# A change to a kernel

A Trainium2 kernel in raw Bass. Each change is traced through the code before it is run; then its result is given, and at the end why.

## The inputs

From the reference program:

~~~python
D_MODEL = 1024
BATCH = 1
SEQ = 1024
DEPTH = 2
GRID_W = 64
CTX_LEN = 256
EPS = 1e-6
F_GROUPS = 4
F_GDIM = 64
F_WIDTH = F_GROUPS * F_GDIM
NA_HEADS = 8
HEAD_DIM = 64
NA_WIDTH = NA_HEADS * HEAD_DIM
NA_WIN_R = 8
NA_WIN_C = 16
ATTN_SCALE = HEAD_DIM ** -0.5
ROPE_BASE = 10000.0
ROPE_HALF = HEAD_DIM // 2
ROPE_PER_AXIS = HEAD_DIM // 4
CONV_WIDTH = 256
CONV_K = 3
N_BRANCH = 3
COL_F = 0
COL_Q = COL_F + F_WIDTH
COL_K = COL_Q + NA_WIDTH
COL_V = COL_K + NA_WIDTH
COL_CX = COL_V + NA_WIDTH
COL_CB = COL_CX + CONV_WIDTH
COL_CC = COL_CB + CONV_WIDTH
COL_G = COL_CC + CONV_WIDTH
IN_WIDTH = COL_G + N_BRANCH * D_MODEL
N_EXPERTS = 16
N_GROUPS = 4
EXPERTS_PER_GROUP = N_EXPERTS // N_GROUPS
TOPK_GROUPS = 1
TOP_K = 2
D_EXPERT = 512
MOE_BLOCK = 128
kernel_name = 'hybrid_fourier_na_conv_grouped_moe_dit'
_drawn_inputs = setup_inputs
def setup_inputs(seed: int = 0) -> dict:
    key = jax.random.key(seed)
    ks = jax.random.split(key, 24)
    D = D_MODEL
    def nrm(k, shape, scale):
        return jax.random.normal(k, shape, jnp.float32) * scale
    return {
        'x': nrm(ks[0], (BATCH, SEQ, D), 1.0),
        'c': nrm(ks[1], (BATCH, D), 1.0),
        'ctx': nrm(ks[2], (BATCH, CTX_LEN, D), 1.0),
        'c_ctx': nrm(ks[3], (D,), 1.0),
        'ada_w': nrm(ks[4], (DEPTH, D, 6 * D), 0.5 * D ** -0.5),
        'ada_b': nrm(ks[5], (DEPTH, 6 * D), 0.02),
        'norm1_g': 1.0 + nrm(ks[6], (DEPTH, D), 0.05),
        'w_in': nrm(ks[7], (DEPTH, D, IN_WIDTH), D ** -0.5),
        'qn_g': 1.0 + nrm(ks[8], (DEPTH, HEAD_DIM), 0.05),
        'kn_g': 1.0 + nrm(ks[9], (DEPTH, HEAD_DIM), 0.05),
        'rpb': nrm(ks[10], (DEPTH, NA_HEADS, 2 * NA_WIN_R - 1, 2 * NA_WIN_C - 1), 0.2),
        'conv_w': nrm(ks[11], (DEPTH, CONV_K, CONV_WIDTH), CONV_K ** -0.5),
        'w_f': nrm(ks[12], (DEPTH, F_WIDTH, D), F_WIDTH ** -0.5),
        'w_na': nrm(ks[13], (DEPTH, NA_WIDTH, D), NA_WIDTH ** -0.5),
        'w_cv': nrm(ks[14], (DEPTH, CONV_WIDTH, D), CONV_WIDTH ** -0.5),
        'w_o': nrm(ks[15], (DEPTH, D, D), D ** -0.5),
        'norm2_g': 1.0 + nrm(ks[16], (DEPTH, D), 0.05),
        'router_w': nrm(ks[17], (D, N_EXPERTS), D ** -0.5),
        'router_b': nrm(ks[18], (N_EXPERTS,), 0.01),
        'w1': nrm(ks[19], (DEPTH, N_EXPERTS, D, D_EXPERT), D ** -0.5),
        'w3': nrm(ks[20], (DEPTH, N_EXPERTS, D, D_EXPERT), D ** -0.5),
        'w2': nrm(ks[21], (DEPTH, N_EXPERTS, D_EXPERT, D), D_EXPERT ** -0.5),
    }
def setup_inputs(seed=0):
    import zlib
    import numpy as np
    out = dict(_drawn_inputs(seed))
    spreads = {}
    factors = {'qn_g': 5.909, 'kn_g': 5.512, 'rpb': 6.499}
    for name, (base, spread) in spreads.items():
        noise = np.random.default_rng([zlib.crc32(name.encode()), seed]).standard_normal(out[name].shape)
        drawn = base * np.exp(spread * noise) if base else spread * noise
        out[name] = __import__('jax').numpy.asarray(drawn.astype(out[name].dtype))
    for name, factor in factors.items():
        out[name] = (out[name] * factor).astype(out[name].dtype)
    return out
~~~

## The kernel

This version passes the check below. Parts that the changes do not touch are left out, as marked.

~~~python
import concourse.bass as bass
from concourse import mybir
from contextlib import ExitStack
import numpy as np
F32 = mybir.dt.float32
F32R = mybir.dt.float32r
I32 = mybir.dt.int32
ALU = mybir.AluOpType
ACT = mybir.ActivationFunctionType
AX = mybir.AxisListType
P = 128
D = 1024
# ... lines 13 to 77 left out
def hybrid_backbone(nc, a, out):
    with ExitStack() as es:
# ... lines 80 to 113 left out
        names = {"stage": 0, "used": 0, "pool": 0}
        def sem(name):
            n = names["used"]
            names["used"] += 1
# ... lines 118 to 152 left out
        for n, (stage, args) in enumerate(stages):
            names.update(stage=n, used=0)
# ... lines 155 to 161 left out
PLAN_USED = 96
# ... lines 163 to 185 left out
def apart(eng, passed):
    eng.sem_inc(passed, 1)
# ... lines 188 to 249 left out
def arrive_and_project(s, layer, last):
# ... lines 251 to 290 left out
        rows = [(v, 1, h) for v in (2, 0, 1) for h in range(2)]
    NR = len(rows)
    row_bank = [0, 1, 2, 3] + ([0, 1, 2, 3] if layer == 0 else [6, 7])
    def wait_rows(eng, v, w, halves=2):
        if layer == 0:
            eng.wait_ge((s_gain, s_bc)[v], 2 * w + halves)
        elif w:
            eng.wait_ge(s_bc, rows.index((v, w, 1)) + 1)
    s_w = [sem(f"w_in_{'FQKV'[c]}_loaded") for c in range(4)]
    s_x, s_st = {t: sem(f"x_loaded_{t}") for t in range(NTX if layer else 0, NT)}, [sem(f"stored_{i}") for i in range(4)]
    s_trig, s_tab, s_mm, s_free, s_vc = sem("trig_loaded"), sem("tables"), sem("row_product"), sem("f_rows"), \
        sem("v_rows")
    s_sq, s_ss, s_rt, s_ri, s_xr = sem("q_squared"), sem("q_sums"), sem("q_root"), sem("q_rinv"), sem("q_scaled")
    s_rot, s_sin, s_res = sem("q_rot"), sem("q_sin"), sem("qk_rows")
    s_whi, s_wlo = sem("weights_hi"), sem("weights_lo")
    s_b, s_bc = sem("norm_rows"), sem("norm_rows_copied")
    s_x2, s_xroot, s_rstd, s_a, s_xn = sem("x_squared"), sem("x_root"), sem("x_rstd"), sem("x_scaled"), sem("x_normed")
    s_turn, s_hi, s_lo, s_ahead = sem("turned"), sem("hi"), sem("lo"), [sem(f"conv_weights_loaded_{j}") for j in range(2)]
    s_chi, s_clo = sem("conv_weights_hi"), sem("conv_weights_lo")
    s_first = s["conv_first"] = s["lasting_sem"]("first_conv_product")
    craw = conv_weights(s)
    chi, clo = conv_parts(s)
    if layer == 0:
        weights = [place(a, KD, 512) for a in (raw_at[Q], hi_at[Q], hi_at[V], A_X + 4 * D)]
        s_ada = [sem(f"ada_w_loaded_{i}") for i in range(FIRST_CHUNKS)]
        s_vec, s_small, s_silu, s_eps = sem("vectors_loaded"), sem("small_loaded"), sem("silu_done"), sem("eps_set")
        s_zero, s_bias, s_prod, s_part, s_part2, s_gain = sem("partials_cleared"), sem("ada_bias_loaded"), \
            sem("mod_product"), sem("partials_copied"), sem("partials_copied_too"), sem("gain_rows")
    else:
        s_y, s_go = [sem(f"y_loaded_{t}") for t in range(5)], sem("adds_passed")
        s_gy, s_up, s_xst = sem("gated_by_g2"), sem("x_updated"), [sem(f"x_stored_{i}") for i in range(4)]
    def load_weights(sp, c):
# ... lines 323 to 329 stand in the diff
            if layer == 0:
                def load_x(t):
                    rows = s["a"]["x"][0][t * P:(t + 1) * P] if t < NTX else \
                        s["a"]["ctx"][0][(t - NTX) * P:(t - NTX + 1) * P]
                    sp.dma_start(X[:, t], rows).then_inc(s_x[t], 16)
                def load_ada(i):
                    sp.dma_start(weights[i], s["a"]["ada_w"][0, (2, 3, 0, 1)[i]]).then_inc(s_ada[i], 16)
                sp.dma_start(vec[:], s["a"]["vectors"]).then_inc(s_vec, 16)
                load_ada(0)
                load_ada(1)
                load_x(0)
                load_ada(2)
                load_ada(3)
                load_weights(sp, F)
                load_x(1)
                load_weights(sp, V)
                for t in range(2, NT):
                    load_x(t)
                    if t == 6:
                        sp.dma_start(trig, s["a"]["trig"]).then_inc(s_trig, 16)
                sp.wait_ge(s_prod, FIRST_CHUNKS)
                load_weights(sp, Q)
            else:
                used = sp.value_load(s["plan"][0:1, PLAN_USED:PLAN_USED + 1], min_val=1, max_val=48)
                sp.wait_ge(s["y_added"], used // 2 * 32 + 48)
                apart(sp, s_go)
                for t in range(NT):
                    if t >= 5:
                        sp.wait_ge(s_y[t % 5], 16)
                    sp.dma_start(XN[:, t], s["acc"][t * P:(t + 1) * P]).then_inc(s_y[t % 5], 16)
                    if t == 3:
                        for q in range(NTX, NT):
# ... lines 362 to 769 left out
    return mm
def conv_branch(s, layer, last):
    nc, sem, place, vec, banks = s["nc"], s["sem"], s["place"], s["vec"], s["banks"]
    part = s["part"]
    HI, LO, YC = part(A_H, NT, KD, P), part(A_X, NT, KD, P), place(A_YC, 2, TOK)
    W = 3 * P
    wb = conv_weights(s)
    whi, wlo = conv_parts(s)
    s_first = s["conv_first"]
    s_cos = s["cosine_first"] = s["lasting_sem"]("first_cosine_product")
    U = place(A_U, NT, F_WIDTH)
    at = A_ATT + 4096 + 512
    UW = TOK + 4
    u = place(at, UW)
    xc = [place(at + UW + i * 512, 512) for i in range(2)]
    y = place(A_R + 4 * KD * W + 4096, TOK)
    spans = [(0, 512, 1), (512, 512, 1)] + ([] if last else [(1024, 256, 3)])
    work = [(j, sp) for j in range(2) for sp in spans]
    ada_at = {}
    if layer == 0:
        ada = Modulations(s, FIRST_CHUNKS, CONV_CHUNKS, [place(A_ATT, KD, 512)],
                          place(A_ATT + 4096, 512))
        ada_at = {3 + i * 3 * len(work) // CONV_CHUNKS: i for i in range(CONV_CHUNKS)}
    segs = [(0, SEQ, 0)] + ([] if last else [(SEQ, CTX, SEQ + 2)])
    s_ahead, s_sine, s_fold = sem("cosines_loaded"), sem("sines_loaded"), sem("rows_folded")
    s_whi, s_wlo, s_mm, s_zero = sem("weights_hi"), sem("weights_lo"), sem("conv_product"), sem("conv_zeros")
    s_x, s_g, s_u, s_y = sem("conv_x"), sem("conv_gate"), sem("conv_u"), sem("conv_y")
    NW = len(spans)
    def load_cosines(sp):
        sp.dma_start(cosines(s), s["a"]["dft"][0]).then_inc(s_ahead, 16)
    def multiplied(eng, n, q):
        if n:
# ... lines 802 to 808 stand in the diff
            if layer == 0:
                for i in range(CONV_CHUNKS):
                    ada.load(sp, i)
            if layer:
                load_cosines(sp)
            sp.wait_ge(s_mm, 3 * NW - 3)
            sp.dma_start(sines(s), s["a"]["dft"][1]).then_inc(s_sine, 16)
            if layer == 0:
                sp.wait_ge(ada.product, CONV_CHUNKS)
                load_cosines(sp)
            sp.wait_ge(s_ahead, 16)
            sp.wait_ge(s_sine, 16)
        @block.tensor
        def _(pe):
            turn = None
            for n, (j, (t0, tn, _)) in enumerate(work):
                if n == 0:
                    continue
                if n >= 2:
                    pe.wait_ge(s_g, n - 1)
                    pe.wait_ge(s_u, n - 1)
                for q in range(3):
                    cols = slice(q * P, (q + 1) * P)
                    for k in range(KD):
                        if n == NW and q == 0:
                            pe.wait_ge(s_whi, k + 1)
                            pe.wait_ge(s_wlo, k + 1)
                        mm = split_product(pe, by_tile(banks[3 * (n % 2) + q][:, 0:tn]), (whi[j][:, k, cols], wlo[j][:, k, cols]),
                                           (tiles_of(HI, k, t0, tn), tiles_of(LO, k, t0, tn)), k == 0, k == KD - 1)
                    mm.then_inc(s_mm, 1)
                    if turn is not None:
                        ada.turn(pe, turn)
# ... lines 841 to 851 left out
        def _(act):
            for k in range(KD):
                act.activation(whi[1][:, k], wb[:, 1, k], ACT.Copy).then_inc(s_whi, 1)
            for n, (j, (t0, tn, _)) in enumerate(work):
# ... lines 856 to 860 left out
                act.activation(YC[:, j, t0:t0 + tn], banks[3 * (n % 2) + 1][:, 0:tn], ACT.Copy).then_inc(s_g, 1)
            act.wait_ge(s_g, len(work))
        @block.vector
        def _(dve):
# ... lines 865 to 881 left out
            for n, (j, (t0, tn, off)) in enumerate(work):
# ... lines 883 to 898 left out
                dve.wait_ge(s_u, n + 1)
                for t0, tn, off in segs:
                    w = [vec[:, V_CONV + layer * 6 + j * 3 + i:V_CONV + layer * 6 + j * 3 + i + 1] for i in range(3)]
                    yy = y[:, t0:t0 + tn]
                    if done.n:
                        dve.wait_ge(s_y, done.now())
                    done.up(dve.tensor_scalar(yy, u[:, off:off + tn], w[0], None, ALU.mult))
                    for i in (1, 2):
                        dve.wait_ge(s_y, done.now())
                        done.up(dve.scalar_tensor_tensor(yy, u[:, off + i:off + i + tn], w[i], yy,
                                                         ALU.mult, ALU.add))
                    dve.wait_ge(s_y, done.now())
                    dve.wait_ge(s_g, n + 1)
                    done.up(dve.tensor_tensor(YC[:, j, t0:t0 + tn], yy, YC[:, j, t0:t0 + tn], ALU.mult))
            if layer == 0:
                dve.wait_ge(ada.kept, CONV_CHUNKS)
            dve.wait_ge(s_y, done.now())
def fourier_branch(s, layer, last):
    nc, sem, place, banks = s["nc"], s["sem"], s["place"], s["banks"]
    U, FT = place(A_U, NT, F_WIDTH), place(A_FT, 2, TOK)
    H = SEQ // 2
    at = A_R
    at += 8192
    small = place(at, 4, P)
    dctx = place(at + 512, 2, 2, CTX)
    ab = place(at + 1536, 4, 512)
    s_qk = sem("attention_inputs_loaded")
    NL = 1 + NTX + (0 if last else 1) + 2
    at = A_R + 16384
    odd = [place(at + i * H, H) for i in range(2)]
    mid = place(at + 2 * H, 2)
    alt = place(at + 2 * H + 8, 2)
# ... lines 931 to 937 stand in the diff
            consts = s["a"]["consts"]
            sp.dma_start(small, consts[:, C_DFT:C_DFT + 4 * P].rearrange("p (a b) -> p a b", b=P)).then_inc(s_small, 16)
            sp.dma_start(alt, consts[:, C_ALT:C_ALT + 2]).then_inc(s_small, 16)
            sp.dma_start(dctx, consts[:, C_DCTX:C_DCTX + 4 * CTX].rearrange("p (a b c) -> p a b c", b=2, c=CTX))\
                .then_inc(s_small, 16)
            load_queries_and_keys(s, sp, 0, last, s_qk, s_qk)
            load_bias_rows(s, sp, layer, 0, 0, s_qk)
            sp.wait_ge(s_qk, 16 * NL)
        @block.tensor
        def _(pe):
            def over_tokens(bank, n, ct, tiles, rhs):
                for m, t in enumerate(tiles):
                    mm = pe.matmul(banks[bank][:, 0:n], U[:, t, ct * P:(ct + 1) * P], rhs(m), start=m == 0,
                                   stop=m == len(tiles) - 1)
                mm.then_inc(s_mm, 1)
            for ct in range(2):
                half_spectrum(s, pe, banks[2 + ct], ct, sines(s)).then_inc(s_mm, 1)
            pe.wait_ge(s_small, 48)
            for ct in range(2):
                for t in range(FOLD2):
                    mm = pe.matmul(banks[ct][:, 0:1], folded_rows(s)[0][:, t, ct * P:(ct + 1) * P], alt[:, 0:1],
                                   start=t == 0, stop=t == FOLD2 - 1)
                mm.then_inc(s_mm, 1)
                pe.wait_ge(s_ab, 6 + 2 * ct)
                for w in range(2):
                    mm = pe.matmul(banks[4 + 2 * ct + w][:, 0:H], small[:, w, :], ab[:, 2 * w + ct, :], start=True,
                                   stop=True)
                mm.then_inc(s_fm, 1)
            pe.wait_ge(s_mid, 2)
            pe.matmul(banks[3][:, 0:2], small[:, 0, :], mid, start=True, stop=True).then_inc(s_fm, 1)
            if not last:
                for w in range(2):
# ... lines 970 to 1033 left out
    to = attention_inputs(s)[2][(pair * 6 + k) % 3]
# ... lines 1035 to 1037 left out
def attention(s, layer, last):
# ... lines 1039 to 1061 left out
    for pair in range(PAIRS):
        if pair == 0:
            steps += [("turn", 0, 0), ("turn", 0, 1)]
        for j in range(PER):
            steps.append(("tile", pair * PER + j, 0))
            if j in (4, 5) and pair + 1 < PAIRS:
                steps.append(("turn", pair + 1, j - 4))
    load_of = [0, 1, 1, 2, 3, 4, 4, 5]
    last_user = [0, 2, 3, 4, 6, 7]
    s_zero, s_q, s_k = sem("bias_zeros"), sem("q_loaded"), sem("k_loaded")
    s_v = [sem(f"v_loaded_{b}") for b in range(2)]
    s_bias = [sem(f"bias_loaded_{i}") for i in range(3)]
    s_kt, s_qc, s_kc = sem("qk_turned"), sem("q_copied"), sem("k_copied")
    s_sc, s_bi, s_nm = sem("scores"), sem("biased"), sem("neg_max")
    s_pr, s_ri = sem("probs"), sem("inverse_sums")
    s_t = [sem(f"probs_turned_{i}") for i in range(3)]
    s_c = [sem(f"turned_copied_{i}") for i in range(3)]
    s_pv, s_at, s_ahead = sem("weighted"), sem("normalised"), sem("gate_weights_loaded")
    NQD = NB + (0 if last else 1)
    def local(n):
        return tiles[n][1] < NB
    def groups_of(n, h):
        pair, j = tiles[n]
        ctx = [VC[pair % 2][:, m, h * 64:(h + 1) * 64] for m in range(2)]
        if not local(n):
            return ctx
        rb, cb = divmod(j, 4)
        near = [VW[pair % 2][:, cb * 4 + rb + g, h * 64:(h + 1) * 64] for g in range(3)]
        return near + ctx if h == 0 else ctx + near
    def turned(n, h, m):
        b = pt[n % 2]
# ... lines 1093 to 1099 stand in the diff
            def load_qk(pair):
                sp.wait_ge(s_kt, 4 * pair)
                load_queries_and_keys(s, sp, pair, last, s_q, s_k)
            def load_v(pair, w):
                b, cols = pair % 2, slice(pair * P, (pair + 1) * P)
                if w == 0:
                    if pair >= 2:
                        sp.wait_ge(s_pv, (pair - 1) * PER)
                    sp.dma_start(VC[b], s["v_rows"][SEQ:TOK, cols].rearrange("(t p) d -> p t d", p=P))\
                        .then_inc(s_v[b], 16)
                grid = s["v_rows"][0:SEQ, cols].rearrange("(r c) d -> r c d", c=GRID_W)
                for g in range(4):
                    sp.dma_start(VW[b][:, 4 * w + g], grid[4 * g:4 * g + 4, KEY_C0[w]:KEY_C0[w] + KEY_C])\
                        .then_inc(s_v[b], 16)
            def load_bias(pair, k):
                n = pair * 6 + k
                if n >= 3:
                    was = n - 3
                    sp.wait_ge(s_bi, 2 * ((was // 6) * PER + last_user[was % 6] + 1))
                load_bias_rows(s, sp, layer, pair, k, s_bias[n % 3])
            sp.sem_inc(s_q, 16 * NQD)
            sp.sem_inc(s_k, 16)
            sp.sem_inc(s_bias[0], 32)
            load_bias(0, 1)
            for w in range(4):
                load_v(0, w)
            load_bias(0, 2)
            for pair in range(PAIRS):
                more = pair + 1 < PAIRS
                for k in range(6):
                    if pair or k >= 3:
# ... lines 1131 to 1367 left out
def gates_and_merge(s, layer, last):
# ... lines 1369 to 1399 left out
    zeros = place(ARENA - D, D)
    ada = layer == 0
    pieces = [place(A_R + 6 * TOK + b * D, 2, 512) for b in range(2)]
    sums = place(at + 2048, 2, 512)
    totals = place(at + 2048 + D, 2, 4)
    ada_w = s["a"]["ada_w"].rearrange("l c p k n -> (l c) p k n")
    mods = s["mod"][:].rearrange("p l c w -> p (l c) w")
    gains2 = place(at + 2048 + D + 8, DEPTH, KD, 2)
    if ada:
        s_g2n, s_rt, s_rc, s_rs = sem("gains2"), sem("mod_rows_out"), sem("mod_rows_read"), sem("mod_rows_stored")
        s_pl = [sem(f"ada_w_loaded_{b}") for b in range(2)]
        s_ac, s_sum, s_keep, s_tot = sem("ada_sums"), sem("mod_rows_turned"), sem("mod_kept"), sem("mod_columns")
    U = 3 * NS
    work = [(q, span) for q in range(3) for span in range(NS)]
    def high(q, k):
        return src_hi[0][:, k] if q == 0 else src_hi[1][k // 2][:, k % 2]
    def pairs_of(x):
        return x.rearrange("p (a b) n -> p a (b n)", b=2)
    def first_ada(i, b, q):
        return i * 3 + (3 * b + q + FIRST_CHUNKS + CONV_CHUNKS)
    def ada_steps(i, b, q, n):
        return i * 48 + (48 * b + 16 * q + n + 1)
    def chunks(eng, body, between=None, late=None):
        with eng.Fori(0, KD - 3, 2) as i:
            for b in range(2):
                body(i, b, False, ada)
        if between is not None:
            between()
        body(KD - 2, 0, False, False)
        if late is not None:
            late()
        body(KD - 2, 1, True, False)
# ... lines 1432 to 1438 stand in the diff
            sp.sem_inc(s_w[0], 16)
            sp.sem_inc(s_w[2], 16)
            load_gate_weights(s, sp, layer, 0, 1, s_w[1])
            with sp.Fori(1, KD, 1) as i:
                for q in range(3):
                    sp.wait_ge(s_bm, i * U + (q + 1) * NS)
                    load_gate_weights(s, sp, layer, i, q, s_w[q])
            if ada:
                sp.wait_ge(s_rc, 2)
                sp.dma_start(s["mod_rows"].rearrange("l w (c p) -> c (l w) p", p=P),
                             sums[0:2 * KD, 0].rearrange("c (m p) -> c m p", p=P)).then_inc(s_rs, 16)
                sp.dma_start(s["gain_rows"].rearrange("m (c p) -> c m p", p=P),
                             sums[0:KD, 1].rearrange("c (m p) -> c m p", p=P)).then_inc(s_rs, 16)
            sp.wait_ge(s_zero, 1)
            if last:
                sp.dma_start(s["out"][0, TOK:TOK + P], zeros).then_inc(s_fill, 16)
            else:
                sp.dma_start(s["acc"].rearrange("(p a) d -> p a d", p=P),
                             zeros.unsqueeze(1).broadcast_to([P, TOK // P + 1, D])).then_inc(s_fill, 16)
            sp.dma_start(s["h2_rows"][TOK:TOK + P], zeros).then_inc(s_fill, 16)
            if ada:
                sp.wait_ge(s_rs, 32)
            sp.wait_ge(s_bm, KD * U + 2 * NS)
            sp.dma_start(place(A_ATT, KD, 512), s["a"]["w_o"][layer, 0]).then_inc(s_wo, 16)
            sp.wait_ge(s_wo, 16)
            sp.wait_ge(s_fill, 32)
        @block.tensor
        def _(pe):
            pe.sem_inc(s_bm, U)
            def body(i, b, final, modulate):
                for n, (q, span) in enumerate(work):
                    t0, tn = spans[span]
# ... lines 1471 to 1638 left out
        def _(pool):
# ... lines 1640 to 1643 left out
            def body(i, b, final, modulate):
                for n, (q, span) in enumerate(work):
# ... lines 1646 to 1652 left out
                    apart(pool, s_pool)
# ... lines 1654 to 1661 left out
def mix_and_route(s, layer, last):
    nc, sem, place, vec, mod, banks, part = (s[k] for k in ("nc", "sem", "place", "vec", "mod", "banks", "part"))
    NQ = NTX if last else NT
# ... lines 1665 to 1689 left out
        free[0] += (size + 7) // 8 * 8
        return place(at, *dims)
    S, M, OH = ([cell(*dims) for _ in range(2)] for dims in ((2, EXP), (2, EXP), (2, 2 * EXP)))
    MS = [cell(EXP) for _ in range(2)]
    SB, T1, T2 = cell(2, EXP), cell(2, EXP), cell(2, 2 * EXP)
    hi, both, top, mark = cell(8, 2), cell(8, 2), cell(8), cell(8)
    one, wd, fd = cell(2), cell(2, 2), cell(2, 2)
    sq, root, rstd, sqh = cell(NT), cell(NT), cell(NT), cell(4)
    nb, acc, nbr, cmp, cols, before = cell(8), cell(EXP), cell(EXP), cell(EXP), cell(8), cell(EXP)
    parts = [cell(P) for _ in range(2)]
    info, infof = s["info"], s["info"][:].bitcast(F32)
    dest, plan = s["dest"], s["plan"]
    s_w = [sem(f"w_o_loaded_{i}") for i in range(2)]
    s_xl, s_xst, s_hst = ([sem(f"{name}_{i}") for i in range(3)] for name in ("x_loaded", "x_stored", "h2_stored"))
    s_ld, s_init = sem("constants_loaded"), sem("slots_emptied")
    s_whi, s_wlo, s_mhi, s_mlo = sem("weights_hi"), sem("weights_lo"), sem("merged_hi"), sem("merged_lo")
    s_g1, s_rows, s_one = [sem(f"g1_rows_{w}") for w in range(2)], [sem(f"norm_rows_{w}") for w in range(2)], sem("ones")
    s_mm, s_t, s_x = sem("out_product"), sem("gated_out"), sem("x_updated")
    s_sq, s_rt, s_r, s_a, s_h2 = sem("squares2"), sem("root2"), sem("rstd2"), sem("rows_scaled2"), sem("h2_ready")
    s_half = sem("half_square")
    s_tn, s_tc, s_lg, s_sg = sem("h2_turned"), sem("h2_turned_copied"), sem("logits"), sem("router_scores")
    s_c, s_m, s_wt = sem("routing_step"), sem("chosen"), sem("weights_known")
    s_ms = sem("chosen_before")
    s_pt, s_ptc = sem("logit_parts"), sem("logit_parts_copied")
    s_pp, s_rk, s_dest = sem("ranks"), sem("ranks_read"), sem("slots_known")
    s_cnt, s_nb, s_up, s_cols, s_row = sem("counts"), sem("blocks"), sem("blocks_upto"), sem("plan_columns"), \
        sem("plan_rows")
    s_sent, s_zero, s_w1 = s["pool_dma_sem"]("tokens_sent"), sem("no_tokens_before"), sem("w1_loaded")
    w13 = place(A_W13, 2, 2 * KD, DE)
    w2 = place(A_W13 + 32768, 2, DE // P, D)[:, 0]
    s_w0, s_w2 = sem("w13_loaded"), sem("w2_loaded")
    def order(t, h):
# ... lines 1722 to 1728 stand in the diff
            def load_x(t):
                rows = s["x_rows"][t * P:(t + 1) * P]
                if layer == 0:
                    rows = s["a"]["x"][0][t * P:(t + 1) * P] if t < NTX else \
                        s["a"]["ctx"][0][(t - NTX) * P:(t - NTX + 1) * P]
                sp.dma_start(X[t % 3], rows).then_inc(s_xl[t % 3], 16)
            def load_rows(w):
                row = s["mod_rows"][layer, w:w + 1]
                sp.dma_start(g1[:, w], row[:, 0:D].broadcast_to([P, D])).then_inc(s_g1[w], 16)
                sp.dma_start(mul[:, w], s["gain_rows"][2 * layer + w:2 * layer + w + 1].broadcast_to([P, D]))\
                    .then_inc(s_rows[w], 16)
                sp.dma_start(add[:, w], row[:, D:2 * D].broadcast_to([P, D])).then_inc(s_rows[w], 16)
            load_x(0)
            for i in range(2):
                rows = slice(4 * i, 4 * i + 4)
                sp.dma_start(wo[1][:, rows], s["a"]["w_o"][layer, 1, :, rows]).then_inc(s_w[i], 16)
            load_rows(0)
            load_x(1)
            load_x(2)
            sp.dma_start(rw, s["a"]["router_w"]).then_inc(s_ld, 16)
            sp.dma_start(rt, s["a"]["routing"]).then_inc(s_ld, 16)
            sp.dma_start(info[:].rearrange("p t j c -> p (t j c)"), s["a"]["info_rows"]).then_inc(s_ld, 16)
            sp.dma_start(s["slot_info"], s["a"]["info_empty"]).then_inc(s_init, 16)
            for t in range(NQ):
                if t == NQ - 1:
                    if last:
                        sp.wait_ge(s_mm, 2 * NQ)
                        sp.dma_start(w13[:, 1], s["a"]["w13"][layer, 0]).then_inc(s_w0, 16)
                        sp.dma_start(w2, s["a"]["w2"][layer, 0]).then_inc(s_w2, 16)
                    else:
                        sp.wait_ge(s_lg, 8)
                        sp.dma_start(w13[:, 0, KD:], s["a"]["w13"][layer, 0, :, KD:]).then_inc(s_w0, 16)
# ... lines 1761 to 1782 left out
        def _(pe):
            def product(t, h, turned=None):
# ... lines 1785 to 1787 left out
                if h == 0:
                    pe.wait_ge(s_mlo, t + 1)
# ... lines 1790 to 1947 left out
        def _(dve):
# ... lines 1949 to 1956 left out
            def update(t, h):
# ... lines 1958 to 1963 left out
                if h == 0:
                    dve.wait_ge(s_xl[t % 3], 16 * (t // 3 + 1))
# ... lines 1966 to 2090 left out
            dve.tensor_scalar(cols[:, 1:2], cols[:, 4:5], row, float(EXP * CAP // P), ALU.add, ALU.min)\
                .then_inc(s_cols, 1)
            do(dve.tensor_scalar(before, acc, acc[:, EXP - 1:EXP], 2.0, ALU.is_equal, ALU.mult))
            do(dve.tensor_tensor(before, before, acc, ALU.add))
            do(dve.memset(plan[:, PLAN_BEFORE:PLAN_BEFORE + 2], 0))
            do(dve.tensor_copy(plan[:, PLAN_BEFORE + 2:PLAN_BEFORE + EXP + 1], before[0:1, 0:EXP - 1]))
            do(dve.tensor_copy(plan[:, PLAN_USED:PLAN_USED + 1], acc[0:1, EXP - 1:EXP]))
            dve.wait_ge(s_row, 1)
            for j in range(2):
                do(dve.tensor_copy(plan[:, (PLAN_EXPERT, PLAN_START)[j]:(PLAN_EXPERT, PLAN_START)[j] + 48],
                                   banks[5][0:1, j * P:j * P + 48]))
        @block.gpsimd
        def _(pool):
            def leave_merged(t):
                pool.wait_ge(s_mhi, t + 1)
                at = slice(t * P, (t + 1) * P)
                pool.tensor_tensor(MLO[:, :, at], MERGED[:, :, at], MHI[:, t].bitcast(F32), ALU.subtract)\
                    .then_inc(s_mlo, 1)
            def send(t):
                pool.wait_ge(s_dest, t // 2 + 1)
                for j in range(2):
                    pool.indirect_dma_start(
                        out=s["slot_info"], out_offset=bass.IndirectOffsetOnAxis(dest[:, j, t:t + 1], 0),
                        in_=info[:, t, j], in_offset=None).then_inc(s_sent, 16)
            pool.sem_inc(s_mlo, 1)
            for t in range(1, 3):
                leave_merged(t)
            pool.wait_ge(s_init, 16)
            for i in range(2, NQ + 3):
                if i + 1 < NQ:
                    leave_merged(i + 1)
                if i % 2 == 0 and i >= 4:
                    send(i - 4)
                    send(i - 3)
            pool.wait_ge(s_sent, 32 * NQ)
def experts(s, layer, last):
    nc, sem, place, banks, part, vec = (s[k] for k in ("nc", "sem", "place", "banks", "part", "vec"))
    MAXB = ((SEQ if last else TOK) * 2 + EXP * (P - 1)) // P
    ROUNDS = MAXB // 2
    w13 = place(A_W13, 2, 2 * KD, DE)
    wlo, whi = part(A_W13, 2, 2 * KD, DE), part(A_W13 + 16384, 2, 2 * KD, DE)
    w2 = place(A_W13 + 32768, 2, DE // P, D)
    at = 0
    xb = [place(at + i * D, D) for i in range(2)]
    at += 2 * D
    xhi, xlo = [part(at + i * D, KD, P) for i in range(2)], [part(at + (2 + i) * D, KD, P) for i in range(2)]
    xraw = [place(at + (2 + i) * D, KD, P) for i in range(2)]
    at += 4 * D
    yb = [place(at + i * D, D) for i in range(2)]
    at += 2 * D
    sl, h3, gt = place(at, DE), place(at + DE, DE), place(at + 3 * DE, 4, P)
    gl = h3
    g2 = [place(at + 2 * DE, DE), place(A_W13 + 40960, DE)]
    plan = s["plan"]
    ident = s["ident"]
    PIECES = 4
    PK = 2 * KD // PIECES
    s_w13 = [[sem(f"w13_loaded_{b}_{i}") for i in range(PIECES)] for b in range(2)]
    s_w2 = [sem("w2_loaded_even"), sem("w2_loaded_odd")]
    s_whi, s_split = sem("w13_hi"), sem("w13_split")
    s_xb = [s["pool_dma_sem"](f"slots_loaded_{q}") for q in range(2)]
    s_add = s["y_added"] = s["pool_dma_sem"]("y_added")
    s_ahead, s_free = [sem(f"next_{name}_loaded") for name in ("x", "f", "v")], sem("even_slot_passed")
    s_tail, s_sc, s_b, s_bc = sem("blocks_passed"), sem("scale1_done"), sem("norm_rows"), sem("norm_rows_copied")
    next_rows = [(v, h) for v in (2, 0, 1) for h in range(2)]
    s_nhi, s_nlo, s_room = sem("next_hi"), sem("next_lo"), sem("even_w2_passed")
    s_ig, s_is = ([sem(f"{name}_{q}") for q in range(2)] for name in ("tokens_to_load", "tokens_to_add"))
    togather, toadd = s["togather"], s["toadd"]
    weight = [t[:].bitcast(F32)[:, 1:2] for t in toadd]
    s_tx, s_xh, s_xl, s_h1, s_h3, s_sl, s_g = sem("slots_turned"), sem("slots_hi"), sem("slots_lo"), \
        sem("w1_product"), sem("w3_product"), sem("silu"), sem("gated")
    s_tg, s_gc, s_3c, s_done = sem("gated_turned"), sem("gated_copied"), sem("w3_product_copied"), sem("stores_done")
    s_y, s_yc, s_sp = sem("w2_product"), sem("y_copied"), sem("loads_passed")
    s_pass, s_yz, s_xfirst = sem("gathers_passed"), sem("y_zeroed"), sem("first_slots_lo")
    if last:
        s_g2, s_g2c, s_yg = sem("g2_rows"), sem("g2_rows_copied"), sem("y_times_g2")
    def slot_of(e):
        return (e + last) % 2
    def loaded_ahead(e, i):
        return e == 0 or last and e == 1 and i < PIECES // 2
    def rounds(eng, body):
        used = eng.value_load(plan[0:1, PLAN_USED:PLAN_USED + 1], min_val=1, max_val=MAXB)
        with eng.Fori(0, ROUNDS) as r:
            with eng.If(used > r * 2 + 1):
                body(r)
# ... lines 2176 to 2182 stand in the diff
            for b in range(2):
                sp.sem_inc(s_w2[b], 16)
            def load_w2(e):
                sp.dma_start(w2[:, e % 2], s["a"]["w2"][layer, e]).then_inc(s_w2[e % 2], 16)
            for e in range(EXP):
                b = slot_of(e)
                if e >= 2:
                    before = sp.value_load(plan[0:1, PLAN_BEFORE + e:PLAN_BEFORE + e + 1], min_val=0, max_val=MAXB + 2)
                if e == 1:
                    for q in range(2):
                        sp.wait_ge(s_xb[q], 16)
                for i in range(PIECES):
                    if loaded_ahead(e, i):
                        sp.sem_inc(s_w13[b][i], 16)
                        continue
                    if e >= 2:
                        sp.wait_ge(s_split, e * PIECES + i + 1)
                        if i % (PIECES // 2) == 0:
                            sp.wait_ge((s_h1, s_h3)[2 * i // PIECES], before + 1)
                            apart(sp, s_sp)
                    sp.dma_start(w13[:, b, i * PK:(i + 1) * PK], s["a"]["w13"][layer, e, :, i * PK:(i + 1) * PK])\
                        .then_inc(s_w13[b][i], 16)
                if e == 1:
                    sp.sem_inc(s_w2[0], 16)
                if e >= 2:
                    sp.wait_ge(s_w2[e % 2], 16 * (e // 2 + 1))
                    sp.wait_ge(s_y, before * 2 + 2)
                    apart(sp, s_sp)
                if e >= 1:
                    load_w2(e)
            if not last:
                done = sp.value_load(plan[0:1, PLAN_BEFORE + EXP:PLAN_BEFORE + EXP + 1], min_val=0, max_val=MAXB + 2)
            if not last:
                for s_product in (s_h1, s_h3):
                    sp.wait_ge(s_product, done + 1)
                    apart(sp, s_free)
# ... lines 2219 to 2232 left out
        def _(pe):
# ... lines 2234 to 2262 left out
            slot = pe.snap(slot_of(first), min_val=0, max_val=1)
# ... lines 2264 to 2268 left out
            def turn_gated(r, b):
                pe.wait_ge(s_g, r * 2 + (b + 2))
# ... lines 2271 to 2274 left out
            def down(r, b, e):
                slot = pe.snap(e % 2, min_val=0, max_val=1)
                evens, odds = pe.snap(e // 2 * 16 + 32), pe.snap((e + 1) // 2 * 16 + 16)
# ... lines 2278 to 2287 left out
            def body(r):
                experts_of = [pe.value_load(plan[0:1, bass.ds(r * 2 + (b + PLAN_EXPERT), 1)], min_val=0, max_val=EXP - 1)
                              for b in range(3)]
                slots = [pe.snap(slot_of(e), min_val=0, max_val=1) for e in experts_of]
                for b in range(2):
                    pe.wait_ge(s_xl, r * 4 + (2 * b + 4))
# ... lines 2294 to 2301 left out
            used = rounds(pe, body)
            R = pe.snap(used // 2)
            e = pe.value_load(plan[0:1, bass.ds(R * 2 + PLAN_EXPERT, 1)], min_val=0, max_val=EXP - 1)
            turn_gated(R, 0)
            down(R, 0, e)
            pe.wait_ge(s_h1, R * 2 + 2)
            pe.wait_ge(s_h3, R * 2 + 2)
            pe.wait_ge(s_y, R * 4 + 4)
# ... lines 2310 to 2312 left out
            if not last:
                pe.wait_ge(s_yc, R * 4 + 4)
                apart(pe, s_tail)
# ... lines 2316 to 2322 left out
        def _(act):
# ... lines 2324 to 2344 left out
            def silu(n):
                act.wait_ge(s_h1, n + 2)
                act.wait_ge(s_g, n + 1)
                act.activation(sl, banks[2][:], ACT.Silu).then_inc(s_sl, 1)
            def copy_h3(n):
                act.wait_ge(s_h3, n + 2)
                act.wait_ge(s_g, n + 1)
# ... lines 2352 to 2359 left out
            def load_to_add(r, b):
                act.wait_ge(s_add, r * 32 + (16 * b + 16))
                apart(act, s_done)
# ... lines 2363 to 2372 left out
            def body(r):
                for b in range(2):
                    act.wait_ge(s_xb[b], r * 16 + 32)
                    apart(act, s_done)
# ... lines 2377 to 2384 left out
            used = rounds(act, body)
            R = act.snap(used // 2)
            if not last:
                copy_gated(R, 0)
            load_to_add(R, 0)
            copy_y(R, 0)
# ... lines 2391 to 2395 left out
            for b in range(2):
                act.wait_ge(s_ig[b], R * 16 + 32)
                act.wait_ge(s_xb[b], R * 16 + 32)
            apart(act, s_done)
        @block.vector
        def _(dve):
# ... lines 2402 to 2425 left out
            if last:
                used = dve.value_load(plan[0:1, PLAN_USED:PLAN_USED + 1], min_val=1, max_val=MAXB)
                dve.wait_ge(s_tg, used // 2 * 2 + 2)
                apart(dve, s_tail)
# ... lines 2430 to 2449 left out
        def _(pool):
            pool.sem_inc(s_g, 1)
            pool.sem_inc(s_xl, 2)
            def leave_turned(half, b, n):
                pool.wait_ge(s_xh, n * 4 + (2 * half + 6))
                at = slice(4 * half, 4 * half + 4)
                pool.tensor_tensor(xlo[b][:, at], xraw[b][:, at], xhi[b][:, at].bitcast(F32), ALU.subtract)\
                    .then_inc(s_xl, 1)
            def gate(n):
                pool.wait_ge(s_sl, n + 2)
                pool.wait_ge(s_3c, n + 2)
                pool.tensor_tensor(gl, h3, sl, ALU.mult).then_inc(s_g, 1)
# ... lines 2462 to 2479 left out
                    leave_turned(1, n, n)
                pool.wait_ge(s_tx, 2 * n + 2)
                gather(n, n + 2)
                pool.wait_ge(s_yz, n + 1)
                pool.wait_ge(s_is[n], 16)
                if n:
                    gate(0)
                    pool.wait_ge(s_add, 16)
                add_rows(n)
            def add_block(r, b):
                if last:
                    pool.wait_ge(s_g2c, 2)
                    for h in range(2):
                        pool.wait_ge(s_yc, r * 4 + (2 * b + h + 3))
                        apart(pool, s_pass)
                        y = yb[b][:, h * 512:(h + 1) * 512]
                        pool.tensor_tensor(y, y, g2[h], ALU.mult).then_inc(s_yg, 1)
                    pool.wait_ge(s_yg, r * 4 + (2 * b + 2))
                else:
                    pool.wait_ge(s_yc, r * 4 + (2 * b + 4))
                pool.wait_ge(s_add, r * 32 + (16 * b + 32))
                apart(pool, s_pass)
                add_rows(b)
            def body(r):
                for b in range(2):
                    leave_turned(0, b, r * 2 + (b + 2))
                    gate(r * 2 + (b + 1))
                    leave_turned(1, b, r * 2 + (b + 2))
                    pool.wait_ge(s_tx, r * 4 + (2 * b + 6))
                    pool.wait_ge(s_ig[b], r * 16 + 48)
                    apart(pool, s_pass)
                    gather_rows(b)
                    add_block(r, b)
            used = rounds(pool, body)
            add_block(pool.snap(used // 2), 0)
# ... lines 2515 to 2521 stand in the diff
            used = sp.value_load(s["plan"][0:1, PLAN_USED:PLAN_USED + 1], min_val=1, max_val=48)
            sp.wait_ge(s["y_added"], used // 2 * 32 + 48)
            apart(sp, s_go)
def _constants():
    c = np.zeros((P, C_TOTAL), np.float32)
    c[:, C_ID:C_ID + P] = np.eye(P)
    angle = 2 * np.pi * (np.outer(np.arange(64), np.arange(64)) % 64) / 64
    for i, length in enumerate((SEQ, CTX)):
        for j, m in enumerate((np.cos(angle), -np.sin(angle))):
            m = m / np.sqrt(length * 64)
            at = C_DFT + (2 * i + j) * P
            c[0:64, at:at + 64] = m
            c[64:128, at + 64:at + 128] = m
    angle = 2 * np.pi * (np.outer(np.arange(CTX), np.arange(CTX)) % CTX) / CTX
    d = np.stack([np.cos(angle), np.sin(angle)]).reshape(2, 2, P, CTX).transpose(2, 1, 0, 3)
    c[:, C_DCTX:C_DCTX + 4 * CTX] = d.reshape(P, 4 * CTX)
    c[:, C_SEL:C_SEL + 2] = np.arange(P)[:, None] % 32 == np.arange(2)
    c[:, C_ALT:C_ALT + 2] = 1 - 2 * (np.arange(P)[:, None] % 2)
    for v in range(2):
        for w in range(2):
            c[[w, 32 + w, 64 + w, 96 + w, 2] + [3] * (1 - v), C_PICK + (2 * v + w) * P:C_PICK + (2 * v + w + 1) * P] = 1
    t = np.arange(SEQ)
    inv = np.power(np.float32(10000.0), -np.arange(HD // 4, dtype=np.float32) / np.float32(HD // 4))
    ang = np.concatenate([(t // GRID_W).astype(np.float32)[:, None] * inv,
                          (t % GRID_W).astype(np.float32)[:, None] * inv], 1).astype(np.float32)
    cos, sin = np.cos(ang), np.sin(ang)
    trig = np.stack([np.concatenate([cos, cos], 1), np.concatenate([-sin, sin], 1)])
    trig = trig.reshape(2, NTX, P, HD).transpose(2, 0, 1, 3).astype(np.float32)
    dft = []
    for first, step, tiles in ((0, 4, FOLD2), (2, 4, FOLD2), (1, 2, FOLD)):
        angle = 2 * np.pi * (np.outer(np.arange(tiles * P), np.arange(first, SEQ // 2, step)) % SEQ) / SEQ
# ... lines 2553 to 2641 left out
~~~

## The check

Each version is built for the chip and then run in the instruction-level simulator with its race detector on. The run must end, and the outputs must be finite and agree with the reference within bounds. A version can fail by a data race, a semaphore race, a deadlock, NaN or inf, wrong values, a read of memory that it has not written, or a refusal by the build. The simulator fills memory that was never written with NaN and refuses most reads of bytes that still belong to an earlier tile.

## Change 1, to the kernel above

~~~diff
--- before.py
+++ after.py
@@ -323,7 +323,7 @@
         w = s["a"]["w_rows"]
         sp.dma_start(raw[c], w[layer, :, KS[c] * KD:KS[c] * KD + width[c] * KD].rearrange("p (k n) -> p k n", k=KD))\
             .then_inc(s_w[c], 16)
-    with nc.Block() as block:
+    with nc.Block(no_gpsimd_drain=True) as block:
         @block.sync
         def _(sp):
             s["clear_last"](sp)
@@ -802,7 +802,7 @@
             eng.wait_ge(s_mm, 3 * n + q - 2)
         else:
             eng.wait_ge(s_first, q + 1)
-    with nc.Block() as block:
+    with nc.Block(no_gpsimd_drain=True) as block:
         @block.sync
         def _(sp):
             s["clear_last"](sp)
@@ -931,7 +931,7 @@
     s_small, s_mm, s_ab, s_fm, s_f, s_odd = sem("dft_small_loaded"), sem("dft_product"), sem("dft_copied"), \
         sem("dft_channels"), sem("ft_written"), sem("odd_copied")
     s_mid = sem("middle_copied")
-    with nc.Block() as block:
+    with nc.Block(no_gpsimd_drain=True) as block:
         @block.sync
         def _(sp):
             s["clear_last"](sp)
@@ -1093,7 +1093,7 @@
         if m == 4:
             return b[:, (8 + h) * P:(9 + h) * P]
         return b[:, (4 * h + m) * P:(4 * h + m + 1) * P]
-    with nc.Block() as block:
+    with nc.Block(no_gpsimd_drain=True) as block:
         @block.sync
         def _(sp):
             s["clear_last"](sp)
@@ -1432,7 +1432,7 @@
     def gain_rows_of():
         return [(gains2[:, layer, :, w], 2 * layer + w) for layer, w in ((0, 0), (0, 1), (1, 0))] + \
             [(s["mod"][:, 1, 5 * KD:6 * KD, 0], 3)]
-    with nc.Block() as block:
+    with nc.Block(no_gpsimd_drain=True) as block:
         @block.sync
         def _(sp):
             s["clear_last"](sp)
@@ -1722,7 +1722,7 @@
         return 2 * h + t if t < 2 else 2 * t + h
     def updated(t):
         return order(t, 1) + 1
-    with nc.Block() as block:
+    with nc.Block(no_gpsimd_drain=True) as block:
         @block.sync
         def _(sp):
             s["clear_last"](sp)
@@ -2176,7 +2176,7 @@
         return used
     def block_start(eng, n):
         return eng.value_load(plan[0:1, bass.ds(n + PLAN_START, 1)], min_val=0, max_val=EXP * CAP // P) * P
-    with nc.Block() as block:
+    with nc.Block(no_gpsimd_drain=True) as block:
         @block.sync
         def _(sp):
             s["clear_last"](sp)
@@ -2515,7 +2515,7 @@
 def finish_adds(s, layer, last):
     nc = s["nc"]
     s_go = s["sem"]("adds_passed")
-    with nc.Block() as block:
+    with nc.Block(no_gpsimd_drain=True) as block:
         @block.sync
         def _(sp):
             s["clear_last"](sp)
~~~

### Trace

1. The diff in order. Each hunk replaces `nc.Block()` with `nc.Block(no_gpsimd_drain=True)`.
 - Hunk 1: `arrive_and_project`.
 - Hunk 2: `conv_branch`.
 - Hunk 3: `fourier_branch`.
 - Hunk 4: `attention`.
 - Hunk 5: `gates_and_merge`.
 - Hunk 6: `mix_and_route`.
 - Hunk 7: `experts`.
 - Hunk 8: `finish_adds`.

 No buffer, bank, index, shape or count changes. By its name the flag removes the GpSimd drain at the end of each block.

2. What the removed drain could have ordered. The Trainium skill's page on PSUM says a drain waits for its engine to go fully idle, while a sequencer instruction can fire with earlier engine instructions still in flight. Without the drain, a GpSimd instruction could still be running when the next block starts. Two kinds of fault follow: its output bytes are touched, or its input bytes overwritten, unordered by the next stage, or its semaphore increment lands beside `s["clear_last"](sp)`. Each GpSimd compute tail therefore needs another order, such as an explicit drain or a wait on its last compute increment, by GpSimd itself or by another engine in the block. The drains of the other four engines are not named by the flag.

3. Hunk 6, the fullest GpSimd program printed. Question: is the last `leave_merged` awaited? `pool.sem_inc(s_mlo, 1)` gives 1. `leave_merged` runs for t = 1, 2 and then for i + 1 from 3 to NQ - 1. With NQ = 10 that is nine tiles, a total of 10. PE has `if h == 0: pe.wait_ge(s_mlo, t + 1)`, so t = 9 asks for 10. With NQ = 8 the total is 8 and t = 7 asks for 8. The final subtraction is seen by PE, and the reads of MERGED and MHI are complete with it.

4. Same block, the indirect stores to `slot_info`. `for i in range(2, NQ + 3)` sends at even i from 4. For NQ = 10 these are i = 4, 6, 8, 10, 12, covering tiles 0 to 9. For NQ = 8 they are i = 4 to 10, tiles 0 to 7. Each send issues two DMAs of 16, so the total is 32 * NQ, exactly `pool.wait_ge(s_sent, 32 * NQ)`. The skill's DMA page says the full increment means all data landed. `info`, `dest` and `slot_info` are settled before GpSimd leaves the block, drain or none.

5. Hunk 7, the `gate` chain. `pool.sem_inc(s_g, 1)` gives 1, `gate(0)` in the prologue gives 2, and each of R bodies adds two, for 2R + 2. PE runs `turn_gated(R, 0)`, whose wait is `s_g >= r * 2 + (b + 2)` = 2R + 2. With used = 1, R = 0 and the wait is 2. With R = 10 it is 22, after 1 + 1 + 20 increments. The last gate is awaited.

6. Hunk 7, `leave_turned`. Question: are the splits of the blocks prefetched past the end awaited? The opening `pool.sem_inc(s_xl, 2)` plus two per ordinary block makes the body need `s_xl >= r * 4 + (2 * b + 4)`: 4 at r = 0, b = 0 and 4R + 2 at the last trip r = R - 1, b = 1. The body's splits go through n = (R - 1) * 2 + 3 = 2R + 1, whose second half brings a later count, about 4R + 4 if block 0 uses `s_xfirst`. The printed PE tail waits for `s_h1`, `s_h3`, `s_y`, not `s_xl`. Lines 2310 to 2312 stand right after those tail waits and are left out; whether `s_xl` is awaited there cannot be read. The GpSimd prologue's middle lines are left out too. This stays an open point, not a failure shown.

7. One partial cover for step 6. After the last `leave_turned`, GpSimd still does `pool.wait_ge(s_tx, ...)`, `gather_rows(b)`, `add_block(r, b)` and then the final `add_block`, which waits for `s_yc` and `s_add` with 32R + 32. The earlier adds must land before that last wait passes, so the last split has a long interval behind it. An interval is not a formal edge: the GPSIMD page of the Trainium skill warns that consecutive Pool instructions are no barrier between its cores.

8. Hunk 7, the DMAs. The gathers use `s_xb`, and the act tail waits for `s_xb[b] >= R * 16 + 32` for both b: 32 from two prologue gathers per b, and 16 from each of the R rounds. With that full count awaited, the gathered rows have landed. The token loads are awaited as `s_ig[b] >= R * 16 + 32`.

9. Final `add_rows` in `experts`: the last add is in flight when GpSimd leaves. Is that new? Its semaphore is `s["y_added"]` from `pool_dma_sem`, and the following stage waits `used // 2 * 32 + 48`. The body's `s_add` waits show 16 per add: two prologue adds, 2R in bodies and one last, 32R + 48 in total. Both layer 1's `arrive_and_project` and `finish_adds` wait for that number before touching `acc` or ending. The add was built to cross the block boundary by semaphore.

10. For last, `s_yg`: prologue aside, GpSimd waits on `r * 4 + (2 * b + 2)` after its two multiplies, which is its own increment, before `add_rows`. That closes for the final block also.

11. Hunk 5. The GpSimd lines are partly left out. The `apart(pool, s_pool)` increments are sequencer work issued in order before the exit barrier. The zero-filled region is covered by `sp.wait_ge(s_zero, 1)` and `sp.wait_ge(s_fill, 32)`. The tail lines 1654 to 1661 are left out.

12. Hunks 1 to 4. GpSimd code is not printed. The printed engines end with explicit waits on their own last increments: `act.wait_ge(s_g, len(work))`, `dve.wait_ge(s_y, done.now())`, `sp.wait_ge(s_qk, 16 * NL)`. That shows tails closed by semaphores as a habit, though not proof for GpSimd. Hunk 8 has only sync work, so nothing is lost there.

13. Weighing. Every GpSimd tail whose lines are complete is awaited by count: `s_mlo`, `s_sent`, `s_g`, `s_yg`, `y_added`. The riskiest access is the last prefetched `leave_turned`, with its `s_xl` increment beside the next `clear_last`; if unawaited, it would be a semaphore or data race. Its deciding lines are left out. The in-flight `add_rows` is closed by the `used // 2 * 32 + 48` waits. No printed line produces a failure, so the forecast is a pass.

Verdict before the run: it passes the check (chance of passing: 83 in 100).

### Result

The version failed with a semaphore race.

~~~text
SemaphoreRace: SP (I-13010) clears semaphore 129:slots_lo_6 from 60 to 0 but is not ordered after these increments of it, which may then land after it:
  Pool (I-12951) (incremented it to 60)
~~~

## Trying a fix

Step 6 found this fault. `slots_lo_6` is `s_xl`; Pool's increment to 60 is 4R + 4 with R = 14, from the last `leave_turned(1, ...)`. A repair must wait for that total; Pool's tail holds R, so it can do so before `add_block`.

~~~diff
--- before.py
+++ after.py
@@ -2512,5 +2512,7 @@
                     add_block(r, b)
             used = rounds(pool, body)
-            add_block(pool.snap(used // 2), 0)
+            R = pool.snap(used // 2)
+            pool.wait_ge(s_xl, R * 4 + 4)
+            add_block(R, 0)
 def finish_adds(s, layer, last):
     nc = s["nc"]
~~~

The opening 2, likely 2 for block 1 in the prologue and 4 per round give 4R + 4, so the wait counts every `s_xl` increment and Pool reaches the exit barrier only after them. It depends on nothing later, so a deadlock needs a wrong count, and 60 agrees with this one. The message names stage 6, so the layer 0 stages before it likely cleared cleanly. An unseen Pool tail in layer 1 is the remaining risk. Chance of passing: 84 in 100.

The patched version passed the check.

The run confirms that the wait for `R * 4 + 4` closes the fault and that the likely prologue count holds; it was not run on a chip. The patch cures and keeps all eight hunks, none tested alone. The wait holds back the last `add_block` until the final split is done; a wait after that call would also stand before the exit barrier. "A repair must wait" is too strong: keeping the drain in `experts` would also order the increment.

## Why change 1 failed

A clear needs an order after every increment of its semaphore, also those that no consumer waits for; that rule comes from the message. Before the change the Pool drain at the end of the block gave it: the Trainium skill's PSUM page says that a drain waits for its engine to go idle. On a chip a late increment would leave a wrong count, but whether it can land so late is unclear (not run).

The trace in hindsight. Step 6 reached the fault: it computed the last count as about `4R + 4` against PE's last body wait of `4R + 2`, then left it as an open point. Step 7 went wrong by letting the long path through `add_block(r, b)` weigh against it, although it said itself that an interval is not a formal edge.

Step 13 then listed `s_mlo`, `s_sent`, `s_g`, `s_yg` and `y_added` as awaited and forecast a pass with the one uncovered count set aside. Pool's own tail was printed whole: `add_block(pool.snap(used // 2), 0)`. For a layer that is not last it waits, before `add_rows`, only on `s_yc` and `s_add`, neither of which is raised by the final split, and the block prefetched past the end has no consumer in PE's body.

The message shows that no left-out line, 2310 to 2312 among them, orders the increment to 60 before the clear. That gap should have outweighed an assumed wait elsewhere; the patched version passes with that count awaited by Pool. Steps 3, 4, 5 and 9 count correctly: 10 for `s_mlo`, 32 * NQ, 2R + 2 and 32R + 48.

To carry over. When a change drops an engine's drain at the end of a block, compare each semaphore's final increment with the largest wait on it, above all for work prefetched past the last trip, which no consumer awaits. Where no wait reaches the increment, look for another order between it and the clear, such as a wait on a later instruction that completes after it; a long delay before the clear is not an order.
